# A change to a kernel

A Trainium2 kernel in raw Bass. Each change is traced through the code before it is run; then its result is given, and at the end why.

## The inputs

From the reference program:

~~~python
D_MODEL = 1024
BATCH = 1
SEQ = 256
DEPTH = 2
M_HEADS = 4
M_HEAD_DIM = 64
M_WIDTH = M_HEADS * M_HEAD_DIM
A_HEADS = 8
A_HEAD_DIM = 64
A_WIDTH = A_HEADS * A_HEAD_DIM
S_GROUPS = 16
S_GROUP_DIM = 16
S_WIDTH = S_GROUPS * S_GROUP_DIM
S_STATE = 64
D_MIX = M_WIDTH + A_WIDTH + S_WIDTH
CONV_K = 4
M_CHUNK = 64
MOBA_BLOCK = 256
MOBA_TOPK = 3
MOBA_QCHUNK = 32
ROPE_THETA = 500000.0
ROPE_DIM = A_HEAD_DIM // 4
N_GROUPS = 4
EXPERTS_PER_GROUP = 8
N_EXPERTS = N_GROUPS * EXPERTS_PER_GROUP
EXPERT_TOPK = 2
D_EXPERT = 512
DISPATCH_BLOCK = 128
EPS = 1e-6
COL_SIZES = [M_WIDTH, M_WIDTH, M_WIDTH, M_WIDTH, M_HEADS, M_HEADS,
             A_WIDTH, A_WIDTH, A_WIDTH,
             S_WIDTH]
D_IN = int(sum(COL_SIZES))
COL_SPLITS = [int(c) for c in np.cumsum(COL_SIZES)[:-1]]
kernel_name = "hymba_style_mlstm_moba_s5_hmoe"
F32 = jnp.float32
~~~

The reference program's inputs, by name, type and shape:

~~~text
x: float32 [1, 256, 1024]
norm1_g: float32 [2, 1024]
w_in: float32 [2, 1024, 2824]
m_bias_i: float32 [2, 4]
m_bias_f: float32 [2, 4]
m_conv_w: float32 [2, 4, 512]
m_conv_b: float32 [2, 512]
m_out_g: float32 [2, 4, 64]
a_q_g: float32 [2, 64]
a_k_g: float32 [2, 64]
a_out_g: float32 [2, 8, 64]
s_a_re: float32 [2, 16, 64]
s_a_im: float32 [2, 16, 64]
s_b_re: float32 [2, 16, 64, 16]
s_b_im: float32 [2, 16, 64, 16]
s_c_re: float32 [2, 16, 16, 64]
s_c_im: float32 [2, 16, 16, 64]
s_d: float32 [2, 16, 16]
s_log_dt: float32 [2, 16]
s_glu_w: float32 [2, 256, 256]
s_glu_b: float32 [2, 256]
s_out_g: float32 [2, 16, 16]
w_out: float32 [2, 1024, 1024]
norm2_g: float32 [2, 1024]
r_group_w: float32 [2, 1024, 4]
r_group_b: float32 [2, 4]
r_expert_w: float32 [2, 1024, 32]
r_expert_b: float32 [2, 32]
e_w_gate: float32 [2, 32, 1024, 512]
e_w_up: float32 [2, 32, 1024, 512]
e_w_down: float32 [2, 32, 512, 1024]
~~~

## The kernel

This version passes the check below. Parts that the changes do not touch are left out, as marked.

~~~python
from contextlib import ExitStack
import numpy as np
import concourse.bass as bass
from concourse import mybir
L = 2
T = 256
D = 1024
P = 128
NT = T // P
KD = D // P
DIN = 2824
MH, AH, HD = 4, 8, 64
SG, SH, SS = 16, 16, 64
ST = SG * SS // P
NE, DE = 32, 512
# ... lines 16 to 23 left out
TURN = 6.283185
# ... lines 25 to 32 left out
C_IDENT = 0
# ... lines 34 to 38 left out
C_T = 768
C_COS = C_T + T
C_SIN = C_COS + NT * 8
# ... lines 42 to 46 left out
NC = C_MHALF + 2
R_CW, R_CB, R_MG, R_AG, R_SG, R_SD, R_GB, R_LR, R_LI, R_DT = 0, 16, 20, 22, 26, 28, 30, 32, 40, 48
# ... lines 49 to 71 left out
def build(nc, out, consts, x, norm1_g, w_in, m_bias_i, m_bias_f, m_conv_w, m_conv_b, m_out_g, a_q_g, a_k_g, a_out_g,
          s_a_re, s_a_im, s_b_re, s_b_im, s_c_re, s_c_im, s_d, s_log_dt, s_glu_w, s_glu_b, s_out_g, w_out, norm2_g,
          r_group_w, r_group_b, r_expert_w, r_expert_b, e_w_gate, e_w_up, e_w_down):
    with ExitStack() as ctx:
        def sb(name, shape, dt=F32):
            return ctx.enter_context(nc.sbuf_tensor(name, shape, dt))
        def sem(name):
            return ctx.enter_context(nc.semaphore(name))
        ring = sb("ring", [P, 3, 8192])
        flat = ring[:, :, :].rearrange("p q n -> p (q n)")
        cst = sb("cst", [P, NC])
        xres = sb("xres", [P, NT, D])
        xs = sb("xs", [P, NT, D])
        hT = sb("hT", [P, KD, T])
        mixT = sb("mixT", [P, KD, T])
        rows = sb("rows", [R_DT, P])
        ldt = sb("ldt", [ST, 2 + P])
        pc = sb("pc", [P, NR])
        qkg = sb("qkg", [P, 2, HD])
        rw = sb("rw", [P, KD, 36])
        rb = sb("rb", [P, 36])
        gluw = sb("gluw", [P, 2, T])
        bc = sb("bc", [P, 2, 2, P])
        bi = sb("bi", [MH, 2])
        qk = sb("qk", [P, NT, 2, 512])
        qkT = sb("qkT", [P, 2, 4, T])
        av = sb("av", [P, NT, 512])
        scr = sb("scr", [P, 1024])
        conv = sb("conv", [P, 4, T + 3])
        qkm = sb("qkm", [P, 4, T])
        vm = sb("vm", [P, NT, T])
        so = sb("so", [P, NT, T])
        tab = sb("tab", [P, 2, ST, T])
        uT = sb("uT", [P, 2, T])
        bT = sb("bT", [P, 4, P])
        cT = sb("cT", [P, 4, P])
        gr = sb("gr", [MH, 6, T])
        small = sb("small", [P, 264])
        ctl = sb("ctl", [1, 2 + MAXU], I32)
        before = sb("before", [1, 2])
        idx = sb("idx", [P, 2, NT, 8], U32)
# ... lines 113 to 121 stand in the diff
        prob = hT[:, 0:4, :].rearrange("p (b a) t -> p b (a t)", b=2)
        probT = hT[:, 4:8, :].rearrange("p (b a) t -> p b (a t)", b=2)
        xTe = qkT[:, 0, :, :].rearrange("p a t -> p (a t)")
        Y = qkT[:, 1, :, :].rearrange("p a t -> p (a t)")
        hit = qk[:, 0, 0, :].rearrange("p (a j s) -> p a j s", a=2, j=NT)
# ... lines 127 to 134 left out
        PS = ctx.enter_context(nc.psum_tensor("PS", [P, 8, 512], F32))
        ident = cst[:, C_IDENT:C_IDENT + P]
        ones = cst[:, C_ONES:C_ONES + P]
        eps = cst[:, C_EPS:C_EPS + 1]
        s_cst = sem("constants_in")
        s_x = sem("x_in")
        s_gain = sem("gain_in")
        s_par = sem("small_weights_in")
        NPAR = 23
        s_win = [sem(f"w_in_{c}") for c in range(6)]
        s_wo = sem("w_out_in")
        s_q = [sem(f"quarter_in_{q}") for q in range(3)]
        s_ow = [sem(f"unit_weights_in_{c}") for c in range(3)]
        s_pj = sem("projected")
# ... lines 149 to 153 left out
        s_xT = sem("xs_turned")
# ... lines 155 to 162 left out
        s_bb = sem("B_discrete")
        s_bTp = sem("B_turned")
        s_bT = sem("BT_ready")
        s_dt = sem("steps_exponent")
        s_lr = sem("decay_exponents")
        s_mag = sem("decays_ready")
        s_phi = sem("turns_ready")
        s_frac = sem("phases_ready")
        s_tab = sem("tables_ready")
# ... lines 172 to 179 left out
        s_aq = sem("aqk_copied")
        s_av = sem("av_ready")
# ... lines 182 to 184 left out
        s_gTp = sem("gates_turned")
        s_gT = sem("gates_token_major")
# ... lines 187 to 191 left out
        s_np = sem("m_numerators")
        s_msq = sem("m_squares")
        s_mrs = sem("m_scales")
        s_hm = sem("m_heads_ready")
        s_hmT = sem("m_heads_turned")
        s_mixm = sem("m_mixed")
        s_qn = sem("qk_squares")
        s_qr = sem("qk_scales")
        s_qkn = sem("qk_normed")
        s_qTp = sem("qk_turned")
# ... lines 202 to 213 left out
        s_bup = sem("bu_product")
        s_bu = sem("bu_copied")
        s_wi = sem("w_im")
        s_zi = sem("z_scanned")
        s_xr = sem("state_re")
        s_xi = sem("state_im")
        s_y = sem("y_product")
# ... lines 221 to 240 left out
        s_ctl = sem("units_ready")
        s_xf = sem("x_final")
# ... lines 243 to 266 left out
        mag, phih, phil, dtc, fr, fi, den, t0, t1 = (sc(8 + 8 * i) for i in range(9))
        emt = small[:, 80:88].rearrange("p (j h) -> p j h", j=NT)
        aT = small[:, 88:104].rearrange("p (j w h) -> p j w h", j=NT, w=2)
        mden = small[:, 104:112].rearrange("p (j h) -> p j h", j=NT)
        mss = small[:, 112:120].rearrange("p (j h) -> p j h", j=NT)
        qss = small[:, 120:152].rearrange("p (j a h) -> p j a h", j=NT, a=2)
# ... lines 273 to 309 left out
        def wchunk(c):
            w = sum(n for _, n in CH[c])
            return flat[:, 4096 * c:4096 * c + KD * w].rearrange("p (k n) -> p k n", k=KD)
        wout = ring[:, 0, :].rearrange("p (k n) -> p k n", k=KD)
        def at(ap, l):
            return ap[bass.ds(l, 1)]
        block = ctx.enter_context(nc.Block())
        def wait_apart(eng, s, value):
            value = eng.to_reg(value)
            eng.wait_ge(s_cst, 16)
            eng.wait_ge(s, value)
        def unit(u):
            if u < 2:
                return 0, P, range(u, AH, 2)
            h0 = (0, 4, 1, 5)[u - 2]
            return 1, T, range(h0, h0 + 3, 2)
        @block.sync
        def _(sp):
            def load_sub(kind, half, quarter, e0):
                src = we_v[kind][bass.ds(e0, EG), :, half * 2048:half * 2048 + 2048].rearrange("e p n -> p e n")
                sp.dma_start(ring[:, quarter, :].rearrange("p (e n) -> p e n", e=EG), src).then_inc(s_q[quarter], 16)
            sp.dma_start(xres[:, :, :], x_v).then_inc(s_x, 16)
            with sp.Fori(0, L) as l:
                for c in range(6):
                    a = 0
                    for i, (c0, n) in enumerate(CH[c]):
                        sp.dma_start(wchunk(c)[:, :, a:a + n],
                                     at(win_v, l)[0, :, :, c0:c0 + n]).then_inc(s_win[c], 16)
                        a += n
                wait_apart(sp, s_pj, 12 * l + 4)
                sp.dma_start(wout, at(wo_v, l)[0]).then_inc(s_wo, 16)
                wait_apart(sp, s_pj, 12 * l + 8)
                load_sub(0, 0, 1, l * NE)
                wait_apart(sp, s_pj, 12 * l + 12)
                load_sub(0, 1, 2, l * NE)
                wait_apart(sp, s_op, 2 * l + 2)
                load_sub(1, 0, 0, l * NE)
                with sp.Fori(0, NG - 1) as g:
                    for q in range(3, 9):
                        wait_apart(sp, s_sub, l * (6 * NG) + g * 6 + (q - 2))
                        load_sub(q % 6 // 2, q % 2, (q + 1) % 3, l * NE + g * EG + (EG if q >= 6 else 0))
                for q in range(3, 6):
                    wait_apart(sp, s_sub, l * (6 * NG) + (6 * (NG - 1) + q - 2))
                    load_sub(q // 2, q % 2, (q + 1) % 3, l * NE + (NG - 1) * EG)
                wait_apart(sp, s_ctl, l + 1)
                n_u = sp.value_load(ctl[0:1, 0:1], min_val=1, max_val=MAXU - 1)
                u_0 = sp.value_load(ctl[0:1, 1:2], min_val=0, max_val=L * (MAXU - 1))
                wait_apart(sp, s_sub, (l + 1) * (6 * NG))
                with sp.Fori(0, n_u) as u:
                    e = sp.value_load(ctl[0:1, bass.ds(u + 2, 1)], min_val=0, max_val=NE - 1)
                    for kind in range(3):
                        wait_apart(sp, s_ou[kind], u_0 + u + 1)
                        sp.dma_start(flat[:, 4096 * kind:4096 * kind + 4096],
                                     we_v[kind][bass.ds(l * NE + e, 1)][0]).then_inc(s_ow[kind], 16)
                wait_apart(sp, s_ou[2], u_0 + n_u + 1)
# ... lines 365 to 415 stand in the diff
                    s, c = tab[:, 1, r, :], tab[:, 0, r, :]
                    if hf == 1:
                        pool.wait_ge(s_frac, 2 * l + 1)
                    pool.tensor_tensor(s, tt, phih[:, r].unsqueeze(2).broadcast_to([P, 4, T]), ALU.mult)
# ... lines 420 to 435 left out
                    pool.tensor_tensor(c, c, rnd, ALU.subtract).then_inc(s_frac, 1)
                def turn_in(i):
                    b = i % 2
                    pool.wait_ge(s_bu, ST * l + (i + 1))
                    if i >= 2:
                        pool.wait_ge(s_xr, ST * l + (i - 1))
# ... lines 442 to 444 left out
                    pool.tensor_tensor(zz[:, b, 1, :], ptmp[:, 0, :], ptmp[:, 1, :], ALU.subtract).then_inc(s_wi, 1)
                    pool.drain()
                def turn_out(i):
                    b = i % 2
                    pool.wait_ge(s_zi, ST * l + (i + 1))
# ... lines 450 to 452 left out
                    pool.tensor_tensor(bu[:, b, 1, :], ptmp[:, 0, :], ptmp[:, 1, :], ALU.add).then_inc(s_xi, 1)
                    pool.drain()
                pool.wait_ge(s_tab, 2 * l + 1)
                turn_in(0)
                for i in range(ST):
                    if i + 1 == ST // 2:
                        pool.wait_ge(s_tab, 2 * l + 2)
                    if i + 1 < ST:
# ... lines 461 to 468 stand in the diff
                act.wait_ge(S.gath, n + 1)
                act.copy(xTe, PS[:, 0:2, :].rearrange("p b n -> p (b n)")).then_inc(S.xte, 1)
                wait_product(act, S.gate, n)
                act.activation(es, PS[:, 2, :], ACT.Exp, scale=-1.0).then_inc(S.eg, 1)
                act.wait_ge(S.hps, n + 1)
                act.copy(hTe, PS[:, 4, :]).then_inc(S.hte, 1)
                wait_product(act, S.down, n)
                act.copy(Y, PS[:, 6:8, :].rearrange("p b n -> p (b n)")).then_inc(S.ys, 1)
            def half_turned(n, j):
# ... lines 478 to 483 stand in the diff
                act.wait_ge(s_pc, l + 1)
                act.activation(dtc, pc[:, R_DT:R_DT + ST], ACT.Exp).then_inc(s_dt, 1)
                act.wait_ge(s_lr, l + 1)
                act.activation(mag, t0, ACT.Exp).then_inc(s_mag, 1)
                act.wait_ge(s_pj, 12 * l + 1)
                act.copy(uT[:, :, :].rearrange("p a n -> p (a n)"), PS[:, 0, :]).then_inc(s_uT, 1)
                act.wait_ge(s_cvz, l + 1)
                for c in range(2):
                    act.wait_ge(s_pj, 12 * l + (3 + c))
# ... lines 493 to 495 left out
                act.copy(cT[:, :, :].rearrange("p a n -> p (a n)"), PS[:, 5, :]).then_inc(s_cT, 1)
# ... lines 497 to 499 left out
                act.activation(gr[:, 2, :], gr[:, 2, :], ACT.Ln, bias=1.0).then_inc(s_gl, 1)
                for j in range(NT):
                    act.wait_ge(s_pj, 12 * l + (5 + j))
                    act.copy(vm[:, j, :], PS[:, j, 0:256]).then_inc(s_vm, 1)
                    act.activation(so[:, j, :], PS[:, j, 256:512], ACT.Exp, scale=-1.0).then_inc(s_oe, 1)
                act.wait_ge(s_cy, l + 1)
                act.activation(scr[:, :], qkm[:, :, :].rearrange("p c t -> p (c t)"), ACT.Exp,
                               scale=-1.0).then_inc(s_ce, 1)
                for a in range(2):
# ... lines 509 to 514 stand in the diff
                    act.wait_ge(s_dp, MH * l + (h + 1))
                    if h >= 2:
                        act.wait_ge(s_pm, MH * l + (h - 1))
# ... lines 518 to 550 stand in the diff
                    if u >= 2:
                        act.wait_ge(s_pTp, 6 * l + (u - 1))
                    for i, h in enumerate(hs):
                        last = act.activation(prob[:, u % 2, w * i:w * i + w], PS[:, u % 2, w * i:w * i + w], ACT.Exp,
# ... lines 555 to 562 stand in the diff
                act.wait_ge(s_ge, l + 1)
                act.activation(scr[:, 512:1024], scr[:, 512:1024], ACT.Exp, scale=-1.5957691216057308).then_inc(s_gx, 1)
                act.wait_ge(s_glu, l + 1)
                for c in range(2):
                    last = act.activation(scr[:, 512 + T * c:512 + T * c + T], PS[:, 6, T * c:T * c + T], ACT.Exp,
                                          bias=ngb[:, c:c + 1], scale=-1.0)
# ... lines 569 to 572 left out
                act.activation(scr[:, 512:1024], scr[:, 512:1024], ACT.Exp, scale=-0.5).then_inc(s_yr, 1)
                half_turned(l, 1)
                act.wait_ge(s_rg, l + 1)
                act.activation(pex, pex, ACT.Exp).then_inc(s_rge, 1)
                act.wait_ge(s_rv, l + 1)
                act.activation(dif, dif, ACT.Exp).then_inc(s_rve, 1)
                with act.Fori(0, NG) as g:
                    slots(G, l * NG + g)
                wait_apart(act, s_ctl, l + 1)
# ... lines 582 to 586 left out
        def _(dve):
            V = nc.vector
            V.memset(conv[:, :, 0:3], 0.0).then_inc(s_cvz, 1)
            V.memset(before[:, :], 0.0).then_inc(s_xf, 1)
            V.drain()
            def norm_rows(n, l, gi):
                for j in range(NT):
                    V.tensor_tensor_reduce(xs[:, j, :], xres[:, j, :], xres[:, j, :], 1.0, 0.0, ALU.mult, ALU.add,
                                           ss[:, j:j + 1])
                V.drain()
                V.tensor_scalar(ss, ss, 1.0 / D, EPS, ALU.mult, ALU.add).then_inc(s_ss, 1)
                dve.wait_ge(s_rs, 2 * l + (gi + 1))
                dve.wait_ge(s_gain, 32 * l + (16 * gi + 16))
                for j in range(NT):
                    last = V.scalar_tensor_tensor(xs[:, j, :], xres[:, j, :], rs[:, j:j + 1], gain, ALU.mult, ALU.mult)
                last.then_inc(s_xs, 1)
                for b in (0, 2):
                    dve.wait_ge(s_xT, 8 * l + (4 * gi + b + 1))
                    V.tensor_copy(hT[:, 2 * b:2 * b + 2, :].rearrange("p k t -> p (k t)"), PS[:, b, :]).then_inc(s_hTv, 1)
# ... lines 606 to 635 left out
            def bcast(ap, n):
                return ap.unsqueeze(len(ap.shape)).broadcast_to(list(ap.shape) + [n])
            dve.wait_ge(s_cst, 16)
            dve.wait_ge(s_x, 16)
            with dve.Fori(0, L) as l:
# ... lines 641 to 656 left out
                lr, li = pc[:, R_LR:R_LR + ST], pc[:, R_LI:R_LI + ST]
# ... lines 658 to 707 left out
                V.tensor_tensor(qf, qf, scr[:, :], ALU.mult).then_inc(s_qkm, 1)
                dve.wait_ge(s_oe, 2 * l + 2)
                sf = so[:, :, :].rearrange("p j n -> p (j n)")
# ... lines 711 to 716 stand in the diff
                        V.tensor_tensor(scr[:, 0:512], qk[:, j, a, :], qk[:, j, a, :], ALU.mult)
                        V.drain()
                        last = V.tensor_reduce(qss[:, j, a, :], scr[:, 0:512].rearrange("p (h d) -> p h d", h=AH), X,
# ... lines 720 to 734 stand in the diff
                V.tensor_copy(mden, PS[:, 5, 384:392].rearrange("p (j h) -> p j h", j=NT))
                V.drain()
# ... lines 737 to 742 left out
                hm = qkm[:, 0:2, :].rearrange("p c (h d) -> p c h d", h=MH)
                V.tensor_tensor(hm, PS[:, 7, :].rearrange("p (j h d) -> p j h d", j=NT, h=MH), bcast(mden, HD), ALU.mult)
                V.drain()
                V.tensor_tensor(scr[:, 0:512].rearrange("p (j h d) -> p j h d", j=NT, h=MH), hm, hm, ALU.mult)
# ... lines 747 to 781 stand in the diff
                        last = V.tensor_scalar(mixT[:, c, :], PS[:, 7, T * c:T * c + T], pc[:, R_MG + c:R_MG + c + 1],
                                               None, ALU.mult)
                    last.then_inc(s_mixm, 1)
                va, vb = scr[:, 0:256], scr[:, 256:512]
                def turn_in(i):
                    b = i % 2
                    dve.wait_ge(s_bu, ST * l + (i + 1))
                    if i >= 2:
                        dve.wait_ge(s_xi, ST * l + (i - 1))
# ... lines 791 to 797 left out
                def turn_out(i):
                    b = i % 2
                    dve.wait_ge(s_wi, ST * l + (i + 1))
# ... lines 801 to 808 left out
                def maxima(u):
                    j, w, hs = unit(u)
                    m = amx[:, j, hs.start:hs.stop:2]
                    dve.wait_ge(s_as, 6 * l + (u + 1))
                    V.tensor_reduce(m, PS[:, u % 2, :].rearrange("p (h k) -> p h k", k=w), X, ALU.max)
                    V.drain()
                    V.tensor_scalar(m, m, -0.125, None, ALU.mult).then_inc(s_mx, 1)
                def turned(u):
                    dve.wait_ge(s_pTp, 6 * l + (u + 1))
                    if u >= 2:
                        dve.wait_ge(s_pv, 6 * l + (u - 1))
                    V.tensor_copy(probT[:, u % 2, :], PS[:, 2 + u % 2, :]).then_inc(s_pT, 1)
                def heads(j):
# ... lines 822 to 828 left out
                    V.tensor_tensor(scr[:, 512:1024], qk[:, j, 0, :], qk[:, j, 0, :], ALU.mult)
                    V.drain()
                    V.tensor_reduce(oss[:, j, :], scr[:, 512:1024].rearrange("p (h d) -> p h d", h=AH), X,
# ... lines 832 to 886 stand in the diff
                turn_out(4)
                turned(2)
                turn_in(5)
                maxima(4)
# ... lines 891 to 1040 left out
        def _(pe):
# ... lines 1042 to 1116 left out
            with pe.Fori(0, L) as l:
# ... lines 1118 to 1128 left out
                def by_token(j, bank, c):
                    for k in range(KD):
                        last = pe.matmul(PS[:, bank, :], hT[:, k, P * j:P * j + P], wchunk(c)[:, k, 0:512],
                                         start=k == 0, stop=k == KD - 1)
                    last.then_inc(s_pj, 1)
# ... lines 1134 to 1159 left out
                last.then_inc(s_gTp, 1)
                pe.wait_ge(s_win[4], 16 * l + 16)
# ... lines 1162 to 1165 left out
                def decay(h):
                    if h == 0:
                        pe.wait_ge(s_gT, l + 1)
# ... lines 1169 to 1175 left out
                def score(h):
                    r = slice(64 * (h % 2), 64 * (h % 2) + 64)
                    for o, s0, t0_, n in ((0, 0, 0, T), (T, P, P, P)):
# ... lines 1179 to 1184 stand in the diff
                score(0)
                pe.wait_ge(s_vm, 2 * l + 2)
# ... lines 1187 to 1192 stand in the diff
                                     (lambda j: PS[:, 5, 384 + MH * j + h:385 + MH * j + h], lambda s: ones[:, 0:1])):
                        pe.matmul(dst(0), pm[:, 0:P], rhs(0), start=True, stop=True)
                        pe.matmul(dst(1), pm[:, P:T], rhs(0), start=True, stop=False)
                        last = pe.matmul(dst(1), pm[:, T:T + P], rhs(1), start=False, stop=True)
# ... lines 1197 to 1243 stand in the diff
                        pe.wait_ge(s_pr, 6 * l + (u - 1))
                    else:
                        pe.wait_ge(s_qT, 4 * l + 4)
                    for i, h in enumerate(hs):
                        r = slice(64 * (h % 2), 64 * (h % 2) + 64)
                        pe.matmul(PS[:, u % 2, w * i:w * i + w], qkT[r, 0, h // 2, P * j:P * j + P],
# ... lines 1250 to 1255 stand in the diff
                        pe.wait_ge(s_pT, 6 * l + (u - 1))
                    for i in range(4):
                        last = pe.transpose(PS[:, 2 + u % 2, P * i:P * i + P], prob[:, u % 2, P * i:P * i + P], ident)
                    last.then_inc(s_pTp, 1)
                def values(u):
                    j, w, hs = unit(u)
                    pe.wait_ge(s_pT, 6 * l + (u + 1))
                    for i, h in enumerate(hs):
                        for k in range(w // P):
# ... lines 1265 to 1274 stand in the diff
                bu_product(3)
                turn_probs(0)
                values(0)
                y_product(2)
# ... lines 1279 to 1371 left out
~~~

## The check

Each version is built for the chip and then run in the instruction-level simulator with its race detector on. The run must end, and the outputs must be finite and agree with the reference within bounds. A version can fail by a data race, a semaphore race, a deadlock, NaN or inf, wrong values, a read of memory that it has not written, or a refusal by the build. The simulator fills memory that was never written with NaN and refuses most reads of bytes that still belong to an earlier tile.

## Change 1, to the kernel above

~~~diff
--- before.py
+++ after.py
@@ -113,9 +113,9 @@
         gain = av[:, :, :].rearrange("p a n -> p (a n)")
         bmat = bc[:, 0, :, :].rearrange("p r (i h) -> p r i h", h=SH)
         cmat = bc[:, 1, :, :].rearrange("p r (c s) -> p r c s", s=SS)
-        pm = xs[:, 1, 0:384]
+        pm = mixT[:, 2:4, :].rearrange("p c n -> p (c n)")[:, 0:384]
         dec = conv[:, :, :].rearrange("p c n -> p (c n)")[:, 0:768].rearrange("p (b n) -> p b n", b=2)
-        rnd = xs[:, 0, :].rearrange("p (i t) -> p i t", t=T)
+        rnd = mixT[:, 0:4, :]
         bu = xs[:, 0, :].rearrange("p (b c t) -> p b c t", b=2, c=2)
         zz = xs[:, 1, :].rearrange("p (b c t) -> p b c t", b=2, c=2)
         ptmp = mixT[:, 6:8, :]
@@ -365,51 +365,47 @@
             sp.wait_ge(s_xf, L + 1)
             sp.dma_start(out_v, xres[:, :, :]).then_inc(s_out, 16)
             sp.wait_ge(s_out, 16)
+        def load_small(eng, l):
+            eng.dma_start(gain, at(norm1_g, l)[0:1, :].broadcast_to([P, D])).then_inc(s_gain, 16)
+            n = 0
+            def par(dst, src):
+                nonlocal n
+                n += 1
+                eng.dma_start(dst, src).then_inc(s_par, 16)
+            def row(r, src, k):
+                par(rows[r:r + k, :], src)
+            row(R_LR, at(s_a_re, l).rearrange("l (i a) s -> (l i) (a s)", a=2), ST)
+            row(R_LI, at(s_a_im, l).rearrange("l (i a) s -> (l i) (a s)", a=2), ST)
+            par(ldt[:, 0:2], at(s_log_dt, l).rearrange("l (i a) -> (l i) a", a=2))
+            row(R_CW, at(m_conv_w, l).rearrange("l j (c p) -> (l j c) p", p=P), 16)
+            row(R_CB, at(m_conv_b, l).rearrange("l (c p) -> (l c) p", p=P), 4)
+            row(R_MG, at(m_out_g, l).rearrange("l (c h) d -> (l c) (h d)", h=2), 2)
+            row(R_AG, at(a_out_g, l).rearrange("l (c h) d -> (l c) (h d)", h=2), 4)
+            row(R_SG, at(s_out_g, l).rearrange("l (c h) d -> (l c) (h d)", h=8), 2)
+            row(R_SD, at(s_d, l).rearrange("l (c h) d -> (l c) (h d)", h=8), 2)
+            row(R_GB, at(s_glu_b, l).rearrange("l (c p) -> (l c) p", p=P), 2)
+            for r, (b, c) in enumerate(((s_b_re, s_c_re), (s_b_im, s_c_im))):
+                par(bmat[:, r], at(b, l).rearrange("l (i a) s h -> (l a s) i h", a=2))
+                par(cmat[:, r], at(c, l).rearrange("l (c g) h s -> (l g h) c s", c=2))
+            par(gluw[:, :, :], at(s_glu_w, l).rearrange("l (c p) n -> (l p) c n", p=P))
+            par(bi[:, 0:1], at(m_bias_i, l).rearrange("l h -> h l"))
+            par(bi[:, 1:2], at(m_bias_f, l).rearrange("l h -> h l"))
+            par(qkg[:, 0, :], at(a_q_g, l).broadcast_to([P, HD]))
+            par(qkg[:, 1, :], at(a_k_g, l).broadcast_to([P, HD]))
+            par(rw[:, :, 0:4], at(r_group_w, l).rearrange("l (p k) n -> (l p) k n", k=KD))
+            par(rw[:, :, 4:36], at(r_expert_w, l).rearrange("l (p k) n -> (l p) k n", k=KD))
+            par(rb[:, 0:4], at(r_group_b, l).broadcast_to([P, 4]))
+            par(rb[:, 4:36], at(r_expert_b, l).broadcast_to([P, NE]))
+            assert n == NPAR, n
         @block.gpsimd
         def _(pool):
-            pool.dma_start(cst[:, :], consts).then_inc(s_cst, 16)
-            def load_gain(g, l):
-                pool.dma_start(gain, at(g, l)[0:1, :].broadcast_to([P, D])).then_inc(s_gain, 16)
+            pool.wait_ge(s_cst, 16)
             def rsqrt_rows(n):
                 pool.wait_ge(s_ss, n + 1)
                 pool.tensor_tensor(rs, ss, cst[:, C_MHALF:C_MHALF + 2], ALU.pow).then_inc(s_rs, 1)
-            with pool.Fori(0, L) as l:
-                wait_apart(pool, s_xf, l + 1)
-                load_gain(norm1_g, l)
-                n = 0
-                def par(dst, src):
-                    nonlocal n
-                    n += 1
-                    pool.dma_start(dst, src).then_inc(s_par, 16)
-                def row(r, src, k):
-                    par(rows[r:r + k, :], src)
-                row(R_LR, at(s_a_re, l).rearrange("l (i a) s -> (l i) (a s)", a=2), ST)
-                row(R_LI, at(s_a_im, l).rearrange("l (i a) s -> (l i) (a s)", a=2), ST)
-                par(ldt[:, 0:2], at(s_log_dt, l).rearrange("l (i a) -> (l i) a", a=2))
-                row(R_CW, at(m_conv_w, l).rearrange("l j (c p) -> (l j c) p", p=P), 16)
-                row(R_CB, at(m_conv_b, l).rearrange("l (c p) -> (l c) p", p=P), 4)
-                row(R_MG, at(m_out_g, l).rearrange("l (c h) d -> (l c) (h d)", h=2), 2)
-                row(R_AG, at(a_out_g, l).rearrange("l (c h) d -> (l c) (h d)", h=2), 4)
-                row(R_SG, at(s_out_g, l).rearrange("l (c h) d -> (l c) (h d)", h=8), 2)
-                row(R_SD, at(s_d, l).rearrange("l (c h) d -> (l c) (h d)", h=8), 2)
-                row(R_GB, at(s_glu_b, l).rearrange("l (c p) -> (l c) p", p=P), 2)
-                for r, (b, c) in enumerate(((s_b_re, s_c_re), (s_b_im, s_c_im))):
-                    par(bmat[:, r], at(b, l).rearrange("l (i a) s h -> (l a s) i h", a=2))
-                    par(cmat[:, r], at(c, l).rearrange("l (c g) h s -> (l g h) c s", c=2))
-                par(gluw[:, :, :], at(s_glu_w, l).rearrange("l (c p) n -> (l p) c n", p=P))
-                par(bi[:, 0:1], at(m_bias_i, l).rearrange("l h -> h l"))
-                par(bi[:, 1:2], at(m_bias_f, l).rearrange("l h -> h l"))
-                par(qkg[:, 0, :], at(a_q_g, l).broadcast_to([P, HD]))
-                par(qkg[:, 1, :], at(a_k_g, l).broadcast_to([P, HD]))
-                par(rw[:, :, 0:4], at(r_group_w, l).rearrange("l (p k) n -> (l p) k n", k=KD))
-                par(rw[:, :, 4:36], at(r_expert_w, l).rearrange("l (p k) n -> (l p) k n", k=KD))
-                par(rb[:, 0:4], at(r_group_b, l).broadcast_to([P, 4]))
-                par(rb[:, 4:36], at(r_expert_b, l).broadcast_to([P, NE]))
-                assert n == NPAR, n
-                pool.wait_ge(s_cst, 16)
+            def layer(l):
                 rsqrt_rows(2 * l)
                 pool.wait_ge(s_phi, l + 1)
-                pool.wait_ge(s_xT, 8 * l + 4)
                 for hf in range(2):
                     r = slice(4 * hf, 4 * hf + 4)
                     tt = cst[:, C_T:C_T + T].unsqueeze(1).broadcast_to([P, 4, T])
@@ -461,8 +457,13 @@
                         turn_in(i + 1)
                     turn_out(i)
                 wait_apart(pool, s_pv, 6 * l + 6)
-                load_gain(norm2_g, l)
+                pool.dma_start(gain, at(norm2_g, l)[0:1, :].broadcast_to([P, D])).then_inc(s_gain, 16)
                 rsqrt_rows(2 * l + 1)
+            with pool.Fori(0, L - 1) as l:
+                layer(l)
+                wait_apart(pool, s_ctl, l + 1)
+                load_small(pool, l + 1)
+            layer(L - 1)
         @block.scalar
         def _(act):
             def slots(S, n):
@@ -478,6 +479,8 @@
                 for b in (1, 3):
                     act.wait_ge(s_xT, 8 * n + 4 * j + b + 1)
                     act.copy(hT[:, 2 * b:2 * b + 2, :].rearrange("p k t -> p (k t)"), PS[:, b, :]).then_inc(s_hTa, 1)
+            act.dma_start(cst[:, :], consts).then_inc(s_cst, 16)
+            load_small(act, 0)
             act.wait_ge(s_cst, 16)
             with act.Fori(0, L) as l:
                 half_turned(l, 0)
@@ -509,6 +512,15 @@
                     for j in range(NT):
                         act.wait_ge(s_pj, 12 * l + (7 + 2 * a + j))
                         act.copy(qk[:, j, a, :], PS[:, 2 * (1 - a) + j, :]).then_inc(s_aq, 1)
+                def rms(out_, in_, w):
+                    act.activation(out_, in_, ACT.Ln, bias=eps, scale=1.0 / w)
+                    act.drain()
+                    return act.activation(out_, out_, ACT.Exp, scale=-0.5)
+                def copy_bu(i):
+                    act.wait_ge(s_bup, ST * l + (i + 1))
+                    if i >= 2:
+                        act.wait_ge(s_y, ST * l + (i - 1))
+                    act.copy(bu[:, i % 2, :, :].rearrange("p c t -> p (c t)"), PS[:, 6, :]).then_inc(s_bu, 1)
                 act.wait_ge(s_gT, l + 1)
                 act.activation(emt, aT[:, :, 1, :], ACT.Exp).then_inc(s_fl, 1)
                 for h in range(MH):
@@ -518,33 +530,24 @@
                     act.activation(dec[:, h % 2, 0:256], PS[:, 4, 0:256], ACT.Exp, bias=aT[:, 0, 0, h:h + 1])
                     act.activation(dec[:, h % 2, 256:384], PS[:, 4, 256:384], ACT.Exp,
                                    bias=aT[:, 1, 0, h:h + 1]).then_inc(s_de, 1)
+                    if h == 0:
+                        act.wait_ge(s_qn, l + 1)
+                        rms(qss, qss, HD).then_inc(s_qr, 1)
+                    if h == 1:
+                        for hf in range(2):
+                            r = slice(4 * hf, 4 * hf + 4)
+                            act.wait_ge(s_frac, 2 * l + (hf + 1))
+                            act.activation(tab[:, 0, r, :], tab[:, 0, r, :], ACT.Sin, scale=TURN)
+                            act.activation(tab[:, 1, r, :], tab[:, 1, r, :], ACT.Sin, scale=TURN).then_inc(s_tab, 1)
+                act.wait_ge(s_bTp, l + 1)
+                act.copy(bT[:, :, :].rearrange("p a n -> p (a n)"), PS[:, 5, :]).then_inc(s_bT, 1)
+                copy_bu(0)
                 for j in range(NT):
                     act.wait_ge(s_pj, 12 * l + (11 + j))
                     act.copy(av[:, j, :], PS[:, 2 + j, :]).then_inc(s_av, 1)
-                def rms(out_, in_, w):
-                    act.activation(out_, in_, ACT.Ln, bias=eps, scale=1.0 / w)
-                    act.drain()
-                    return act.activation(out_, out_, ACT.Exp, scale=-0.5)
-                act.wait_ge(s_qn, l + 1)
-                rms(qss, qss, HD).then_inc(s_qr, 1)
+                copy_bu(1)
                 act.wait_ge(s_msq, l + 1)
                 rms(mss, mss, HD).then_inc(s_mrs, 1)
-                for hf in range(2):
-                    r = slice(4 * hf, 4 * hf + 4)
-                    act.wait_ge(s_frac, 2 * l + (hf + 1))
-                    act.activation(tab[:, 0, r, :], tab[:, 0, r, :], ACT.Sin, scale=TURN)
-                    act.activation(tab[:, 1, r, :], tab[:, 1, r, :], ACT.Sin, scale=TURN).then_inc(s_tab, 1)
-                act.wait_ge(s_bTp, l + 1)
-                act.copy(bT[:, :, :].rearrange("p a n -> p (a n)"), PS[:, 5, :]).then_inc(s_bT, 1)
-                def copy_bu(i):
-                    act.wait_ge(s_bup, ST * l + (i + 1))
-                    if i >= 2:
-                        act.wait_ge(s_y, ST * l + (i - 1))
-                    act.copy(bu[:, i % 2, :, :].rearrange("p c t -> p (c t)"), PS[:, 6, :]).then_inc(s_bu, 1)
-                copy_bu(0)
-                copy_bu(1)
-                copy_bu(2)
-                copy_bu(3)
                 for u in range(6):
                     j, w, hs = unit(u)
                     act.wait_ge(s_mx, 6 * l + (u + 1))
@@ -555,8 +558,7 @@
                                               bias=amx[:, j, h:h + 1], scale=0.125,
                                               accum_out=ars[:, j, h:h + 1])
                     last.then_inc(s_pr, 1)
-                    if u < 4:
-                        copy_bu(4 + u)
+                    copy_bu(2 + u)
                 for j in range(NT):
                     act.wait_ge(s_osq, 2 * l + (j + 1))
                     rms(oss[:, j, :], oss[:, j, :], HD).then_inc(s_ors, 1)
@@ -711,6 +713,8 @@
                 V.tensor_scalar(sf, sf, 1.0, None, ALU.add)
                 V.drain()
                 V.reciprocal(sf, sf)
+                dve.wait_ge(s_gTp, l + 1)
+                V.tensor_copy(aT.rearrange("p j w h -> p (j w h)"), PS[:, 4, 0:16]).then_inc(s_gT, 1)
                 for a in range(2):
                     for j in range(NT):
                         dve.wait_ge(s_aq, 4 * l + (2 * a + j + 1))
@@ -720,15 +724,75 @@
                                                ALU.add)
                         V.drain()
                 last.then_inc(s_qn, 1)
-                dve.wait_ge(s_gTp, l + 1)
-                V.tensor_copy(aT.rearrange("p j w h -> p (j w h)"), PS[:, 4, 0:16]).then_inc(s_gT, 1)
+                def rotated(n):
+                    a, j = n // 2, n % 2
+                    if n == 0:
+                        dve.wait_ge(s_qr, l + 1)
+                    v = qk[:, j, a, :].rearrange("p (h d) -> p h d", h=AH)
+                    V.tensor_tensor(v, v, bcast(qss[:, j, a, :], HD), ALU.mult)
+                    V.drain()
+                    V.tensor_tensor(v, v, qkg[:, a, :].unsqueeze(1).broadcast_to([P, AH, HD]), ALU.mult)
+                    V.drain()
+                    cs = cst[:, C_COS + 8 * j:C_COS + 8 * j + 8].unsqueeze(1).broadcast_to([P, AH, 8])
+                    sn = cst[:, C_SIN + 8 * j:C_SIN + 8 * j + 8].unsqueeze(1).broadcast_to([P, AH, 8])
+                    w = scr[:, 0:256].rearrange("p (n h d) -> p n h d", n=4, h=AH)
+                    V.tensor_tensor(w[:, 0], v[:, :, 0:8], cs, ALU.mult)
+                    V.tensor_tensor(w[:, 1], v[:, :, 8:16], sn, ALU.mult)
+                    V.tensor_tensor(w[:, 2], v[:, :, 8:16], cs, ALU.mult)
+                    V.tensor_tensor(w[:, 3], v[:, :, 0:8], sn, ALU.mult)
+                    V.drain()
+                    V.tensor_tensor(v[:, :, 0:8], w[:, 0], w[:, 1], ALU.subtract)
+                    V.tensor_tensor(v[:, :, 8:16], w[:, 2], w[:, 3], ALU.add).then_inc(s_qkn, 1)
+                    V.drain()
+                def discrete_b():
+                    dve.wait_ge(s_tab, 2 * l + 2)
+                    dve.wait_ge(s_mag, l + 1)
+                    are, aim = scr[:, 0:8], scr[:, 8:16]
+                    V.tensor_tensor(are, mag, tab[:, 0, :, 1], ALU.mult)
+                    V.tensor_tensor(aim, mag, tab[:, 1, :, 1], ALU.mult)
+                    V.tensor_tensor(den, lr, lr, ALU.mult)
+                    V.tensor_tensor(t1, li, li, ALU.mult)
+                    V.drain()
+                    V.tensor_scalar(are, are, -1.0, None, ALU.add)
+                    V.tensor_tensor(den, den, t1, ALU.add)
+                    V.drain()
+                    V.reciprocal(den, den)
+                    V.tensor_tensor(fr, are, lr, ALU.mult)
+                    V.tensor_tensor(fi, aim, lr, ALU.mult)
+                    V.tensor_tensor(t0, aim, li, ALU.mult)
+                    V.tensor_tensor(t1, are, li, ALU.mult)
+                    V.drain()
+                    V.tensor_tensor(fr, fr, t0, ALU.add)
+                    V.tensor_tensor(fi, fi, t1, ALU.subtract)
+                    V.drain()
+                    V.tensor_tensor(fr, fr, den, ALU.mult)
+                    V.tensor_tensor(fi, fi, den, ALU.mult)
+                    V.drain()
+                    bb = scr[:, 512:1024].rearrange("p (r i a h) -> p r i a h", r=2, i=ST, a=2)
+                    pp = scr[:, 0:512].rearrange("p (n i h) -> p n i h", n=4, i=ST)
+                    V.memset(scr[:, 512:1024], 0.0)
+                    V.tensor_tensor(pp[:, 0], bmat[:, 0], bcast(fr, SH), ALU.mult)
+                    V.tensor_tensor(pp[:, 1], bmat[:, 1], bcast(fi, SH), ALU.mult)
+                    V.tensor_tensor(pp[:, 2], bmat[:, 1], bcast(fr, SH), ALU.mult)
+                    V.tensor_tensor(pp[:, 3], bmat[:, 0], bcast(fi, SH), ALU.mult)
+                    V.drain()
+                    for a in range(2):
+                        r = slice(64 * a, 64 * a + 64)
+                        V.tensor_tensor(bb[r, 0, :, a, :], pp[r, 0], pp[r, 1], ALU.subtract)
+                        last = V.tensor_tensor(bb[r, 1, :, a, :], pp[r, 2], pp[r, 3], ALU.add)
+                    last.then_inc(s_bb, 1)
                 for h in range(MH):
                     dve.wait_ge(s_de, MH * l + (h + 1))
                     dve.wait_ge(s_sp, MH * l + (h + 1))
                     if h >= 1:
                         dve.wait_ge(s_np, MH * l + h)
+                    else:
+                        dve.wait_ge(s_frac, 2 * l + 2)
                     V.scalar_tensor_tensor(pm, PS[:, 5, 0:384], 0.125, dec[:, h % 2, :], ALU.mult,
                                            ALU.mult).then_inc(s_pm, 1)
+                    rotated(h)
+                    if h == 1:
+                        discrete_b()
                 dve.wait_ge(s_np, MH * l + MH)
                 V.memset(conv[:, :, 0:3], 0.0).then_inc(s_cvz, 1)
                 dve.wait_ge(s_fl, l + 1)
@@ -747,35 +811,16 @@
                 V.drain()
                 V.tensor_reduce(mss, scr[:, 0:512].rearrange("p (j h d) -> p j h d", j=NT, h=MH), X,
                                 ALU.add).then_inc(s_msq, 1)
-                dve.wait_ge(s_mrs, l + 1)
-                V.tensor_tensor(hm, hm, bcast(mss, HD), ALU.mult)
-                V.drain()
-                hf_ = qkm[:, 0:2, :].rearrange("p c n -> p (c n)")
-                V.tensor_tensor(hf_, hf_, sf, ALU.mult).then_inc(s_hm, 1)
-                dve.wait_ge(s_qr, l + 1)
-                for a in range(2):
-                    for j in range(NT):
-                        v = qk[:, j, a, :].rearrange("p (h d) -> p h d", h=AH)
-                        V.tensor_tensor(v, v, bcast(qss[:, j, a, :], HD), ALU.mult)
-                        V.drain()
-                        V.tensor_tensor(v, v, qkg[:, a, :].unsqueeze(1).broadcast_to([P, AH, HD]), ALU.mult)
-                        V.drain()
-                        cs = cst[:, C_COS + 8 * j:C_COS + 8 * j + 8].unsqueeze(1).broadcast_to([P, AH, 8])
-                        sn = cst[:, C_SIN + 8 * j:C_SIN + 8 * j + 8].unsqueeze(1).broadcast_to([P, AH, 8])
-                        w = scr[:, 0:256].rearrange("p (n h d) -> p n h d", n=4, h=AH)
-                        V.tensor_tensor(w[:, 0], v[:, :, 0:8], cs, ALU.mult)
-                        V.tensor_tensor(w[:, 1], v[:, :, 8:16], sn, ALU.mult)
-                        V.tensor_tensor(w[:, 2], v[:, :, 8:16], cs, ALU.mult)
-                        V.tensor_tensor(w[:, 3], v[:, :, 0:8], sn, ALU.mult)
-                        V.drain()
-                        V.tensor_tensor(v[:, :, 0:8], w[:, 0], w[:, 1], ALU.subtract)
-                        V.tensor_tensor(v[:, :, 8:16], w[:, 2], w[:, 3], ALU.add).then_inc(s_qkn, 1)
-                        V.drain()
                 for n in range(4):
                     a, j = n // 2, n % 2
                     dve.wait_ge(s_qTp, 4 * l + (n + 1))
                     V.tensor_copy(qkT[:, a, :, P * j:P * j + P],
                                   PS[:, n, :].rearrange("p (c t) -> p c t", c=4)).then_inc(s_qT, 1)
+                dve.wait_ge(s_mrs, l + 1)
+                V.tensor_tensor(hm, hm, bcast(mss, HD), ALU.mult)
+                V.drain()
+                hf_ = qkm[:, 0:2, :].rearrange("p c n -> p (c n)")
+                V.tensor_tensor(hf_, hf_, sf, ALU.mult).then_inc(s_hm, 1)
                 def mix_m():
                     dve.wait_ge(s_hmT, l + 1)
                     for c in range(2):
@@ -832,55 +877,19 @@
                                     ALU.add).then_inc(s_osq, 1)
                     dve.wait_ge(s_ors, 2 * l + (j + 1))
                     V.tensor_tensor(o, o, bcast(oss[:, j, :], HD), ALU.mult).then_inc(s_on, 1)
-                mix_m()
-                dve.wait_ge(s_tab, 2 * l + 2)
-                dve.wait_ge(s_mag, l + 1)
-                are, aim = scr[:, 0:8], scr[:, 8:16]
-                V.tensor_tensor(are, mag, tab[:, 0, :, 1], ALU.mult)
-                V.tensor_tensor(aim, mag, tab[:, 1, :, 1], ALU.mult)
-                V.tensor_tensor(den, lr, lr, ALU.mult)
-                V.tensor_tensor(t1, li, li, ALU.mult)
-                V.drain()
-                V.tensor_scalar(are, are, -1.0, None, ALU.add)
-                V.tensor_tensor(den, den, t1, ALU.add)
-                V.drain()
-                V.reciprocal(den, den)
-                V.tensor_tensor(fr, are, lr, ALU.mult)
-                V.tensor_tensor(fi, aim, lr, ALU.mult)
-                V.tensor_tensor(t0, aim, li, ALU.mult)
-                V.tensor_tensor(t1, are, li, ALU.mult)
-                V.drain()
-                V.tensor_tensor(fr, fr, t0, ALU.add)
-                V.tensor_tensor(fi, fi, t1, ALU.subtract)
-                V.drain()
-                V.tensor_tensor(fr, fr, den, ALU.mult)
-                V.tensor_tensor(fi, fi, den, ALU.mult)
-                V.drain()
-                bb = scr[:, 512:1024].rearrange("p (r i a h) -> p r i a h", r=2, i=ST, a=2)
-                pp = scr[:, 0:512].rearrange("p (n i h) -> p n i h", n=4, i=ST)
-                V.memset(scr[:, 512:1024], 0.0)
-                V.tensor_tensor(pp[:, 0], bmat[:, 0], bcast(fr, SH), ALU.mult)
-                V.tensor_tensor(pp[:, 1], bmat[:, 1], bcast(fi, SH), ALU.mult)
-                V.tensor_tensor(pp[:, 2], bmat[:, 1], bcast(fr, SH), ALU.mult)
-                V.tensor_tensor(pp[:, 3], bmat[:, 0], bcast(fi, SH), ALU.mult)
-                V.drain()
-                for a in range(2):
-                    r = slice(64 * a, 64 * a + 64)
-                    V.tensor_tensor(bb[r, 0, :, a, :], pp[r, 0], pp[r, 1], ALU.subtract)
-                    last = V.tensor_tensor(bb[r, 1, :, a, :], pp[r, 2], pp[r, 3], ALU.add)
-                last.then_inc(s_bb, 1)
                 turn_in(0)
                 turn_in(1)
+                maxima(0)
                 turn_out(0)
+                mix_m()
                 turn_out(1)
+                maxima(1)
                 turn_in(2)
-                maxima(0)
+                turned(0)
                 turn_in(3)
-                maxima(1)
                 turn_out(2)
-                turned(0)
+                turned(1)
                 turn_out(3)
-                turned(1)
                 maxima(2)
                 turn_in(4)
                 maxima(3)
@@ -1179,6 +1188,32 @@
                         last = pe.matmul(PS[:, 5, o:o + n], qkm[r, 2 + h // 2, s0:s0 + P], qkm[r, h // 2, t0_:t0_ + n],
                                          start=True, stop=True)
                     last.then_inc(s_sp, 1)
+                def turn_b():
+                    pe.wait_ge(s_bb, l + 1)
+                    for i in range(4):
+                        last = pe.transpose(PS[:, 6, P * i:P * i + P], scr[:, 512 + P * i:512 + P * i + P], ident)
+                    last.then_inc(s_bTp, 1)
+                def bu_product(i):
+                    r = slice(32 * (i % 4), 32 * (i % 4) + 32)
+                    if i == 0:
+                        pe.wait_ge(s_bT, l + 1)
+                    else:
+                        pe.wait_ge(s_bu, ST * l + i)
+                    for c in range(2):
+                        last = pe.matmul(PS[:, 6, T * c:T * c + T], bT[r, 2 * c + i // 4, :], uT[r, i // 4, :],
+                                         start=True, stop=True)
+                    last.then_inc(s_bup, 1)
+                def v_part(h):
+                    j = h // 2
+                    if h == 0:
+                        pe.wait_ge(s_win[5], 16 * l + 16)
+                    if h % 2 == 0:
+                        pe.wait_ge(s_aq, 4 * l + (j + 1))
+                    for k in range(4 * (h % 2), 4 * (h % 2) + 4):
+                        last = pe.matmul(PS[:, 2 + j, :], hT[:, k, P * j:P * j + P], wchunk(5)[:, k, 0:512],
+                                         start=k == 0, stop=k == KD - 1)
+                    if h % 2 == 1:
+                        last.then_inc(s_pj, 1)
                 decay(0)
                 pe.wait_ge(s_qkm, l + 1)
                 pe.wait_ge(s_cT, l + 1)
@@ -1187,6 +1222,11 @@
                 for h in range(MH):
                     if h + 1 < MH:
                         decay(h + 1)
+                    v_part(h)
+                    if h == 2:
+                        turn_b()
+                    if h == 3:
+                        bu_product(0)
                     pe.wait_ge(s_pm, MH * l + (h + 1))
                     for dst, rhs in ((lambda j: PS[:, 7, T * j + HD * h:T * j + HD * h + HD],
                                       lambda s: vm[:, s, HD * h:HD * h + HD]),
@@ -1197,47 +1237,7 @@
                     last.then_inc(s_np, 1)
                     if h + 1 < MH:
                         score(h + 1)
-                pe.wait_ge(s_win[5], 16 * l + 16)
-                for j in range(NT):
-                    pe.wait_ge(s_aq, 4 * l + (j + 1))
-                    by_token(j, 2 + j, 5)
-                for n in range(4):
-                    a, j = n // 2, n % 2
-                    pe.wait_ge(s_qkn, 4 * l + (n + 1))
-                    if n >= 2:
-                        pe.wait_ge(s_av, 2 * l + (n - 1))
-                    for c in range(4):
-                        last = pe.transpose(PS[:, n, P * c:P * c + P], qk[:, j, a, P * c:P * c + P], ident)
-                    last.then_inc(s_qTp, 1)
-                pe.wait_ge(s_hm, l + 1)
-                for c in range(2):
-                    for j in range(NT):
-                        last = pe.transpose(PS[:, 7, T * c + P * j:T * c + P * j + P], qkm[:, j, P * c:P * c + P], ident)
-                last.then_inc(s_hmT, 1)
-                pe.wait_ge(s_bb, l + 1)
-                for i in range(4):
-                    last = pe.transpose(PS[:, 5, P * i:P * i + P], scr[:, 512 + P * i:512 + P * i + P], ident)
-                last.then_inc(s_bTp, 1)
-                def bu_product(i):
-                    r = slice(32 * (i % 4), 32 * (i % 4) + 32)
-                    if i == 0:
-                        pe.wait_ge(s_bT, l + 1)
-                    else:
-                        pe.wait_ge(s_bu, ST * l + i)
-                    for c in range(2):
-                        last = pe.matmul(PS[:, 6, T * c:T * c + T], bT[r, 2 * c + i // 4, :], uT[r, i // 4, :],
-                                         start=True, stop=True)
-                    last.then_inc(s_bup, 1)
-                def y_product(i):
-                    m = 32 * (i % 4)
-                    if i == 0:
-                        pe.wait_ge(s_mixm, l + 1)
-                    pe.wait_ge(s_xr, ST * l + (i + 1))
-                    pe.wait_ge(s_xi, ST * l + (i + 1))
-                    for c in range(2):
-                        last = pe.matmul(PS[m:m + 32, 7, T * (i // 4):T * (i // 4) + T], cT[:, 2 * c + i // 4, m:m + 32],
-                                         bu[:, i % 2, c, :], start=c == 0, stop=c == 1)
-                    last.then_inc(s_y, 1)
+                bu_product(1)
                 def scores(u):
                     j, w, hs = unit(u)
                     if u >= 2:
@@ -1250,6 +1250,31 @@
                                   qkT[r, 1, h // 2, 0:w], start=True, stop=False)
                         last = pe.matmul(PS[:, u % 2, w * i + w - P:w * i + w], ident, mqk, start=False, stop=True)
                     last.then_inc(s_as, 1)
+                for n in range(4):
+                    a, j = n // 2, n % 2
+                    pe.wait_ge(s_qkn, 4 * l + (n + 1))
+                    if n >= 2:
+                        pe.wait_ge(s_av, 2 * l + (n - 1))
+                    for c in range(4):
+                        last = pe.transpose(PS[:, n, P * c:P * c + P], qk[:, j, a, P * c:P * c + P], ident)
+                    last.then_inc(s_qTp, 1)
+                scores(0)
+                scores(1)
+                pe.wait_ge(s_hm, l + 1)
+                for c in range(2):
+                    for j in range(NT):
+                        last = pe.transpose(PS[:, 7, T * c + P * j:T * c + P * j + P], qkm[:, j, P * c:P * c + P], ident)
+                last.then_inc(s_hmT, 1)
+                def y_product(i):
+                    m = 32 * (i % 4)
+                    if i == 0:
+                        pe.wait_ge(s_mixm, l + 1)
+                    pe.wait_ge(s_xr, ST * l + (i + 1))
+                    pe.wait_ge(s_xi, ST * l + (i + 1))
+                    for c in range(2):
+                        last = pe.matmul(PS[m:m + 32, 7, T * (i // 4):T * (i // 4) + T], cT[:, 2 * c + i // 4, m:m + 32],
+                                         bu[:, i % 2, c, :], start=c == 0, stop=c == 1)
+                    last.then_inc(s_y, 1)
                 def turn_probs(u):
                     pe.wait_ge(s_pr, 6 * l + (u + 1))
                     if u >= 2:
@@ -1265,10 +1290,6 @@
                             last = pe.matmul(PS[:, 4 + j, HD * h:HD * h + HD], probT[:, u % 2, w * i + P * k:w * i + P * k + P],
                                              av[:, k, HD * h:HD * h + HD], start=k == 0, stop=k == w // P - 1)
                     last.then_inc(s_pv, 1)
-                bu_product(0)
-                bu_product(1)
-                scores(0)
-                scores(1)
                 y_product(0)
                 bu_product(2)
                 y_product(1)
~~~

### Trace

1. The diff, hunk by hunk:
 - `pm` moves from `xs[:, 1, 0:384]` to 384 columns of `mixT[:, 2:4]`. `rnd` moves from `xs[:, 0]` to `mixT[:, 0:4]`.
 - The small loads become `load_small(eng, l)`. ACT runs it for layer 0, and gpsimd runs it after `s_ctl` for later layers. The constants load moves to ACT.
 - Pool's body becomes `layer(l)`; the `s_xT` wait and the `s_xf` wait go.
 - ACT: `rms` of `qss` moves into head 0 and the `Sin` calls into head 1. The `bT` copy and `copy_bu(0)` move before the `av` copies, and `copy_bu(2 + u)` goes in the unit loop.
 - DVE: the `aT` copy moves before the squares. `rotated(h)` and `discrete_b()` move into the head loop, which also gains an `s_frac` wait. The unit order is changed.
 - PE: `turn_b` and `v_part` are added and `bu_product` moves before the head loop, in which `turn_b`, `v_part` and `bu_product(0)` run. `scores(0)` and `scores(1)` move before the `hmT` turns. Banks 2, 3, 5, 6 and 7 are involved.

2. `rnd` and `pm` share `mixT` chunks 2 and 3. Could DVE write `pm` while Pool still uses `rnd`? At head 0 DVE executes `dve.wait_ge(s_frac, 2 * l + 2)`, and Pool's second increment sits on `pool.tensor_tensor(c, c, rnd, ALU.subtract).then_inc(s_frac, 1)`, the last printed `rnd` access. That covers l=0 (value 2) and l=1 (value 4). Mixed output goes to chunks 0 and 1 in `mix_m`, after PE's `s_hmT`, which is past all the numerators. This closes.

3. With the `s_xT` wait gone from Pool, does anything still protect `xs` from the first `bu` write? The writer is ACT's `copy_bu(0)`. ACT itself has waited in `half_turned(l, 0)` for `s_xT` 8l+2 and 8l+4, and 8l+4 is the last turn of that norm. `zz` is written only after `s_bu`. The order survives.

4. Constants: ACT issues the load and waits `s_cst` 16, and Pool now executes `pool.wait_ge(s_cst, 16)` at its start. DVE already waits. In `load_small`, the count is 3 + 7 rows + 4 matrices + gluw + 2 biases + 2 gains + 4 router loads = 23, which equals `NPAR`. Each load is a plain copy, which the Trainium skill permits on ACT's hardware descriptor path. Whether an expert-stage buffer overlaps `gain` or the small weights after `s_ctl` depends on lines 127 to 134 and 891 to 1040, which are left out.

5. Could the new head loop deadlock? Head 0: DVE does `pm`, then `rotated(0)` waits `s_qr` 1, which ACT raises after `dec` of head 0 and `s_qn`, and `s_qn` comes before the loop on DVE. Head 1: DVE's `discrete_b` waits `s_tab` 2, which ACT raises after `s_dp` 2 (`decay(1)`, issued by PE at h=0) and Pool's `s_frac` 2. PE at h=2 waits `s_bb` in `turn_b`, after `decay(3)`. At h=3 PE waits `s_bT` in `bu_product(0)`. ACT reaches that copy after `dec` of head 3, which needs `s_dp` 4 and `s_pm` 2. Both are available. No cycle appears in the printed lines of this loop.

6. Where do the turned B values land, and where are they read? PE's new `turn_b` writes `pe.transpose(PS[:, 6, P * i:P * i + P], scr[...], ident)` for i = 0 to 3, so all 512 columns of bank 6, then raises `s_bTp`. The removed block wrote `PS[:, 5, ...]`. ACT's moved copy reads `act.copy(bT[...], PS[:, 5, :]).then_inc(s_bT, 1)` after `act.wait_ge(s_bTp, l + 1)`. The producer changed banks and the consumer did not. Does another line carry bank 6 into `bT`? In the printed code `bT` has this one writer, and the next read of bank 6 is `copy_bu`, after `bu_product(0)` has overwritten it. So `bT` receives bank 5.

7. What does bank 5 hold then, and who else touches it? The queue on PE around it is:
 - h=2: `decay(3)`, `v_part(2)`, `turn_b` (s_bTp = 1), wait `s_pm` 3, numerators into bank 7, denominators into `PS[:, 5, 384 + MH * j + h]`, then `score(3)` into `PS[:, 5, 0:384]`.
 - h=3: `v_part(3)`, then `bu_product(0)` waiting `s_bT` 1.
 ACT's copy reads columns 0 to 511 of bank 5. Its waits in the head loop and at the copy are `s_dp` up to 4, `s_pm` up to 2, `s_qn` 1, `s_frac` up to 2 and `s_bTp` 1. All of these are met by events at or before `turn_b` in PE's queue. Is ACT made to wait for the h=2 denominators or for `score(3)`? The signals on those writes are `s_np` and `s_sp`, which ACT's printed waits here do not name, and ACT waits for the later `s_bup` 1 and `s_pj` 12 only after the copy. Is PE made to wait for ACT's copy before those writes? The first PE wait on `s_bT` is in `bu_product(0)` at h=3, after `score(3)` has been issued. The `s_pm` 3 wait needs DVE's head 2, which needs `s_de` 3 and `s_sp` 3; neither follows the copy. So nothing orders the read of bank 5 against the two PE writes in it.

8. Is DVE a further party? DVE reads `PS[:, 5, 0:384]` for `pm` at h=2 and h=3. The h=2 read comes after `discrete_b` raised `s_bb`, and it is ordered with ACT's copy only by increments that precede both. The Trainium skill's PSUM page states that any two different engines among TensorE, ScalarE and VectorE on one bank and quadrant at the same time raise a collision, reads against reads included. The h=2 `pm` read and ACT's copy, which first waits for `dec` of head 3, may or may not coincide. The pair in step 7 needs no such chance to be unordered.

9. Even if the copy happened to land cleanly, `bT` would hold decay-product scores and denominators, with columns 392 to 511 left from the `cT` turn that filled bank 5 earlier. Those bytes were written, so this would give finite wrong S5 inputs rather than an uninitialised read. The values are checked only after the run ends.

10. Remaining places. `v_part(0)` writes bank 2 after `s_aq` 1, which ACT raises on the copy of bank 2 (a=0, j=0); j=1 uses `s_aq` 2 for bank 3. The accumulation groups sit in separate banks, so interleaving `turn_b` in bank 6 between the halves of j=1 clears no bits there. `aT` copied before the squares reads bank 4 after `s_gTp`. PE's order after `y_product(2)` is left out, so `turned(1)` before `turn_out(3)` cannot be checked against it.

11. Weighing: the stale bank number in ACT's `bT` copy is present on every schedule. Its first consequence is an ACT read of bank 5 with no order against PE's h=2 denominators and `score(3)`, which a race detector should meet in the first layer. Wrong values would come only later. The forecast is a data race on PSUM bank 5.

Verdict before the run: it fails with a data race (chance of passing: 3 in 100).

### Result

The version failed with a data race.

~~~text
PsumBankConflict: PSUM bank conflict (core 0): Activation READ(PS) and the earlier PE WRITE(PS) both use PSUM bank 5, partitions 0-31, and nothing orders them: the earlier instruction is PE instruction #194 and engine Activation is only synchronized with PE instructions through #188.
Prior Instruction I-1974 :  PE Matmult out=[dt.float32@PS_set+2950:[[4096, 128], [1, 1]]] in=[dt.float32@cst_set+384:[[1604, 128], [1, 1]], dt.float32@mixT_set+768:[[2048, 128], [1, 128]]] start_tensor_calc=False stop_tensor_calc=True tile_size=(128, 128) tile_position=(0, 0)  update:S[m_numerators]++1
Current Instruction I-782 : ACT TensorCopy wait:S[B_turned]>=R[Activation_tmp_684] out=[dt.float32@bT_set:[[512, 128], [1, 512]]] in=[dt.float32@PS_set+2560:[[4096, 128], [1, 512]]]  update:S[BT_ready]++1
~~~

## Trying a fix

Steps 6 and 7 found this fault: the Activation READ, I-782, is the `bT` copy from bank 5, and the PE WRITE, I-1974, is a denominator matmul raising `s_np`, #194, unordered beyond #188. The copy must read bank 6, where `turn_b` writes.

~~~diff
--- before.py
+++ after.py
@@ -541,5 +541,5 @@
                             act.activation(tab[:, 1, r, :], tab[:, 1, r, :], ACT.Sin, scale=TURN).then_inc(s_tab, 1)
                 act.wait_ge(s_bTp, l + 1)
-                act.copy(bT[:, :, :].rearrange("p a n -> p (a n)"), PS[:, 5, :]).then_inc(s_bT, 1)
+                act.copy(bT[:, :, :].rearrange("p a n -> p (a n)"), PS[:, 6, :]).then_inc(s_bT, 1)
                 copy_bu(0)
                 for j in range(NT):
~~~

The copy follows `s_bTp`, and `bu_product(0)`, the next printed writer of bank 6, waits for `s_bT`; later denominators and scores stay in bank 5. No count or space changes. The remaining risk is a fault hidden behind this one: the new unit order against the PE lines left out after `y_product(2)`, or `load_small` after `s_ctl` overlapping an expert buffer. Passing is likelier than not. Chance of passing: 76 in 100.

The patched version stopped with an error in the simulator.

~~~text
RuntimeError: Attempt to update semaphore #102 gain_in in software dma but it must start at 0 and instead its value is 16
~~~

### A second try, on top of the first

The bank fault is gone: the first patch held, and the run shows a second fault that it hid. Change 1 lets ACT run `load_small(act, 0)`, whose gain load raises `s_gain` from 0 to 16 through the hardware path. Pool's load of `norm2_g`, a software DMA, then updates `gain_in`, semaphore #102, first at 16, while the message demands 0. `s_par` repeats the slip: ACT's 23 loads leave it at 368 before Pool's `load_small(pool, l + 1)`. Without a reset to 0 in between, each of these two semaphores needs one descriptor path. A second pair would need changes to the waits on `s_par`, which are not printed; moving every later load would touch more lines. So Pool issues layer 0 as well, before its wait for the constants. ACT keeps the constants load: `s_cst` has no other issuer printed.

~~~diff
--- before.py
+++ after.py
@@ -400,4 +400,5 @@
         @block.gpsimd
         def _(pool):
+            load_small(pool, 0)
             pool.wait_ge(s_cst, 16)
             def rsqrt_rows(n):
@@ -481,5 +482,4 @@
                     act.copy(hT[:, 2 * b:2 * b + 2, :].rearrange("p k t -> p (k t)"), PS[:, b, :]).then_inc(s_hTa, 1)
             act.dma_start(cst[:, :], consts).then_inc(s_cst, 16)
-            load_small(act, 0)
             act.wait_ge(s_cst, 16)
             with act.Fori(0, L) as l:
~~~

Every printed update of `s_gain` and `s_par` now comes from Pool and starts at 0; counts stay 16 for each gain load and 368 per layer. The run had already reached Pool's load after `s_pv` 6, so layer 0's attention order holds. What remains is `load_small` after `s_ctl`: an expert buffer in the left-out lines may overlap `av` or a small weight, and layer 1 is untried. Passing is likely. Chance of passing: 77 in 100.

The patched version passed the check.

Both mended faults no longer appear, and the check's values agree; the patched version was not run on a chip. The bank edit cures the first fault without an added wait, and one issuer for `s_gain` and `s_par` cures the second. This gives up ACT's issue of layer 0's small loads, while its constants load and Pool's later loads stay. No run tested the `s_par` half alone.

## Why change 1 failed

A consumer has to read the bank that its producer filled, and its semaphore protects it only if the next write to that bank is ordered after the read. In the first kernel the turn wrote bank 5 after all heads, and `bu_product(0)` waited for `s_bT` afterwards, so the same copy line was sound.

The second rule is the Trainium skill's DMA page's, as the message narrows it: a semaphore that a software DMA updates must be 0 at its first software DMA use. Here `s_gain` was 0 at ACT's load; the message asks that it be 0 where a software DMA first updates it, and it was 16. Before the change Pool issued every load on those two semaphores.

A chip is harmed too by the bank fault: `bT` gets wrong bytes on any schedule, and accesses that overlap there raise the collision that step 8 cites, with bad data (not run).

The trace in hindsight. The forecast was right, by the true cause. Step 6 decided it: "The producer changed banks and the consumer did not"; step 7 even named the h=2 denominators that the message shows. Step 4 missed the second fault: it counted the loads and allowed them on ACT's path, but did not ask which engine updates `s_gain` and `s_par` later. Step 9 is false in one phrase: "decay-product scores". Bank 5 columns 0 to 383 hold raw `qkm` products; DVE applies the decay factor into `pm`, in `mixT`. Step 9's columns 392 to 511 rest on a `cT` turn whose PE lines are left out. Step 4's overlap doubt and step 10's order past `y_product(2)` also rest on left-out lines; the patched version's pass shows no fault from either in the simulator. Step 1's list of banks omits 0 and 1, which the moved `scores(0)` and `scores(1)` write. Step 8's possible DVE meeting is not named by the message; in the patched version ACT's copy reads bank 6, away from DVE's bank 5 reads.

To carry over. When a change moves a PSUM result to another bank, match the bank number in the producer with that in every consumer, and then check that the next write to that bank, from any engine, is ordered after the consumer's read. When a DMA moves to another engine, also check who else updates its semaphore.
